# A change to a kernel

A Trainium2 kernel in Tile. Each change is traced through the code before it is run; then its result is given, and at the end why.

## The inputs

From the reference program:

~~~python
D_MODEL = 1024
BATCH = 1
SEQ = 512
DEPTH = 2
RWKV_HEADS = 8
RWKV_HEAD_DIM = 64
RWKV_DIM = RWKV_HEADS * RWKV_HEAD_DIM
DECAY_LORA = 64
ICLR_LORA = 64
GATE_LORA = 128
LNX_EPS = 64e-5
MLA_HEADS = 8
QK_NOPE_DIM = 64
QK_ROPE_DIM = 32
V_HEAD_DIM = 64
Q_LORA_RANK = 256
KV_LORA_RANK = 128
ROPE_THETA = 10000.0
Q_BLOCK = 128
NEG_INF = -1e30
FFN_DIM = 2816
CONV_WIDTH = 3
NORM_EPS = 1e-6
MAX_POS_OFFSET = 1024
SHIFT_COLS = 3 * RWKV_DIM + DECAY_LORA + ICLR_LORA + GATE_LORA
MLA_COLS = Q_LORA_RANK + KV_LORA_RANK + QK_ROPE_DIM
GATE_COLS = 2 * D_MODEL
IN_COLS = SHIFT_COLS + MLA_COLS + GATE_COLS
kernel_name = 'hybrid_rwkv7_mla_convffn'
~~~

The reference program's inputs, by name, type and shape:

~~~text
x: float32 [1, 512, 1024]
positions: int32 [1, 512]
attn_norm: float32 [2, 1024]
w_in: float32 [2, 1024, 4256]
mu_shift: float32 [2, 1792]
decay_base: float32 [2, 512]
w_decay_up: float32 [2, 64, 512]
iclr_base: float32 [2, 512]
w_iclr_up: float32 [2, 64, 512]
w_gate_up: float32 [2, 128, 512]
k_k: float32 [2, 512]
k_a: float32 [2, 512]
r_k: float32 [2, 8, 64]
lnx_w: float32 [2, 512]
lnx_b: float32 [2, 512]
w_out_rwkv: float32 [2, 512, 1024]
q_norm: float32 [2, 256]
w_q_up: float32 [2, 256, 768]
kv_norm: float32 [2, 128]
w_kv_up: float32 [2, 128, 1024]
w_out_mla: float32 [2, 512, 1024]
w_out: float32 [2, 1024, 1024]
ffn_norm: float32 [2, 1024]
w_ffn_up: float32 [2, 1024, 5632]
conv_w: float32 [2, 3, 2816]
conv_b: float32 [2, 2816]
w_ffn_down: float32 [2, 2816, 1024]
final_norm: float32 [1024]
~~~

## The kernel

This version passes the check below. Parts that the changes do not touch are left out, as marked.

~~~python
import math
from contextlib import ExitStack, contextmanager
import numpy as np
import concourse.bass as bass
import concourse.tile as tile
from concourse import mybir
F32 = mybir.dt.float32
F32R = mybir.dt.float32r
I32 = mybir.dt.int32
AF = mybir.ActivationFunctionType
ALU = mybir.AluOpType
PSUM = bass.MemoryType.PSUM
DRAM = bass.MemoryType.DRAM
D = 1024
S = 512
DEPTH = 2
HEADS = 8
FFN = 2816
KT = D // 128
FT = FFN // 128
NORM_EPS = 1e-6
LNX_EPS = 64e-5
ATT_SCALE = 96.0 ** -0.5
CDEC = math.exp(-0.5)
VEC = {}
# ... lines 26 to 31 left out
NVEC = _n
C_ID, C_BLK, C_ONE, C_MASK, C_CAUS = 0, 128, 256, 384, 640
C_COL = 1152
COLS = ["invf1", "frac1", "ph1", "sg1", "invf2", "frac2", "ph2", "sg2"]
C_MH = C_COL + len(COLS)
NCONST = C_MH + 32
# ... lines 38 to 53 left out
    inv = np.power(10000.0, -np.arange(0, 32, 2) / 32.0).astype(np.float32)
# ... lines 55 to 63 left out
def _blocks(w):
    k, m = w.shape
    return w.reshape(k // 128, 128, m // 128, 128).transpose(2, 0, 1, 3).reshape(-1, 128, 128)
_W_IN_RWKV = ([np.r_[1664:1792], np.r_[1536:1664]]
              + [np.r_[b + 128 * p:b + 128 * p + 128] for p in range(4) for b in (512, 0, 1024)])
_W_IN_GATE = [np.r_[2208 + 128 * i:2208 + 128 * i + 128] for i in range(16)]
_pe = np.r_[2176:2208]
_sw = np.r_[2192:2208, 2176:2192]
_W_IN_MLA = [np.r_[1792:1920], np.r_[1920:2048], np.r_[2048:2176], np.concatenate([_pe, _pe, _sw, _sw])]
GATES = (range(2, 4), range(4, 6), range(6, 9), range(9, 12), range(12, 16), range(0, 2))
_W_OUT_ORDER = ([(m, k) for m in range(3) for k in range(6)] + [(m, k) for m in range(3) for k in range(6, 8)]
# ... lines 75 to 78 left out
    def tiles(idx):
        if not idx:
            return np.zeros((0, 128, 128), np.float32)
        return _blocks(np.concatenate([w[:, i] for i in idx], axis=1))
    out.append(tiles(_W_IN_RWKV[:2]).reshape(2, 8, 128, 128).transpose(1, 0, 2, 3).reshape(16, 128, 128))
    out.append(tiles([_W_IN_GATE[i] for i in GATES[5]]))
# ... lines 85 to 90 left out
    out.append(tiles([_W_IN_GATE[i] for i in GATES[4]]))
# ... lines 92 to 107 left out
NUNIT = (14 + 1 + 16 + 4 + 2 + 1 + 4 + 4 + 8 + 2 * FT + FT)
NUNITS = DEPTH * NUNIT
HELD = 3
def prep(inputs):
    a = {k: np.asarray(v) for k, v in inputs.items()}
    ws = np.concatenate([_stream(a, l) for l in range(DEPTH)], 0)
    assert ws.shape[0] == NUNITS * 8
    ws = np.ascontiguousarray(ws.reshape(NUNITS, 8, 128, 128).transpose(0, 2, 1, 3)).reshape(NUNITS, 128, 1024)
    vec = np.zeros((128, DEPTH * NVEC), np.float32)
    for l in range(DEPTH):
        for name, (o, n) in VEC.items():
            src = {"mu": "mu_shift"}.get(name, name)
            v = a[src] if src == "final_norm" else a[src][l]
            v = v.reshape(-1)
            if name == "mu":
                v = v[np.concatenate(_W_IN_RWKV)]
            vec[:, l * NVEC + o:l * NVEC + o + n] = v.reshape(n, 128).T
    x = np.ascontiguousarray(a["x"][0].T).reshape(KT, 128, S)
    pos = np.ascontiguousarray(a["positions"].reshape(1, S))
    return {"in_x": x, "in_pos": pos, "in_w": ws, "in_vec": vec, "in_const": _consts()}
def build(ctx, tc, x, pos, wst, vecd, constd, out):
    nc = tc.nc
    V, A, G, PE = nc.vector, nc.scalar, nc.gpsimd, nc.tensor
    def pool(**kw):
        return tc.tile_pool(reuse_waits="tile", **kw)
    cp = ctx.enter_context(pool(name="const", bufs=1))
    wp = ctx.enter_context(pool(name="wts", bufs=2))
    xp = ctx.enter_context(pool(name="xop", bufs=16))
# ... lines 136 to 138 left out
    def accs(name, bufs):
        with pool(name=name, bufs=bufs, space=PSUM) as p:
            accp.append(p)
            yield
            accp.pop()
    dp = ctx.enter_context(pool(name="dram", bufs=1, space=DRAM))
    vec = cp.tile([128, DEPTH * NVEC], F32, name="vec")
    nc.scalar.dma_start(vec, vecd)
    cst = cp.tile([128, NCONST], F32, name="cst")
    ident = cst[:, C_ID:C_ID + 128]
# ... lines 149 to 151 left out
    mhalf = cst[:, C_MH:C_MH + 32]
    col = {n: cst[:, C_COL + i:C_COL + i + 1] for i, n in enumerate(COLS)}
    def vc(l, name, i=0, n=1):
        o = l * NVEC + VEC[name][0] + i
        return vec[:, o:o + n]
    state = {"next": 0}
    ready = []
    def parts(r, hi, lo):
        A.copy(hi, r)
        V.tensor_tensor(lo, r, hi.bitcast(F32), ALU.subtract)
        return hi, lo
    def produce():
        u = state["next"]
        state["next"] = u + 1
        raw = wp.tile([128, 1024], F32, name="raw", tag="raw", bufs=2)
        nc.sync.dma_start(raw, wst[u])
        if u >= NUNITS - HELD:
            tag = "xa" if u < NUNITS - 1 else "xb"
            ready.append([parts(raw[:, c:c + 512], *[xp.tile([128, 512], F32R, name=n, tag=tag, bufs=8)
                                                     for n in ("whi", "wlo")]) for c in (0, 512)])
        else:
            hi, lo = [wp.tile([128, 1024], F32R, name=n, tag=n, bufs=2) for n in ("whi", "wlo")]
            ready.append([parts(raw, hi, lo)])
    def unit():
        while len(ready) < 2 and state["next"] < NUNITS:
            produce()
        return ready.pop(0)
    class Blocks:
        def __init__(self):
            self.cur, self.i = None, 8
        def get(self):
            if self.i == 8:
                self.cur, self.i = unit(), 0
            n = 8 // len(self.cur)
            hi, lo = self.cur[self.i // n]
            c = self.i % n * 128
            self.i += 1
            return hi[:, c:c + 128], lo[:, c:c + 128]
        def whole(self):
            assert self.i == 8
            return unit()[0]
    W = Blocks()
    def mm3(ps, w, xx, first, last):
        PE.matmul(ps, w[0], xx[0], start=first, stop=False)
        PE.matmul(ps, w[0], xx[1], start=False, stop=False)
        PE.matmul(ps, w[1], xx[0], start=False, stop=last)
    def wtile(ops):
        ps = acc()
        for i, o in enumerate(ops):
            mm3(ps, W.get(), o, i == 0, i == len(ops) - 1)
        return ps
    class Part:
        def __init__(self, ops, end):
            self.ops, self.end, self.i, self.ps = ops, end, 0, None
        def go(self, n=8):
            if self.i == 0:
                self.ps = acc()
            for _ in range(min(n, len(self.ops) - self.i)):
                mm3(self.ps, W.get(), self.ops[self.i], self.i == 0, self.i == len(self.ops) - 1)
                self.i += 1
                if self.i == len(self.ops):
                    self.end(self.ps)
    def acc():
        return accp[-1].tile([128, 512], F32, name="acc", tag="acc")
    def split(pool, src, scale, tag, bufs=None):
        hi = pool.tile([128, 512], F32R, name="hi", tag=tag, bufs=bufs)
        lo = pool.tile([128, 512], F32R, name="lo", tag=tag, bufs=bufs)
        if scale is None:
            A.copy(hi, src)
            V.tensor_tensor(lo, src, hi.bitcast(F32), ALU.subtract)
        else:
            A.activation(hi, src, AF.Copy, scale=scale)
            V.scalar_tensor_tensor(lo, src, scale, hi.bitcast(F32), ALU.mult, ALU.subtract)
        return hi, lo
    def xsplit(src, scale, m):
        return split(xp, src, scale, "xa" if m < 4 else "xb", 8)
    def stat():
        return accp[-1].tile([128, 512], F32, name="stat", tag="stat", bufs=2)
    def rsqrt_tok(ps, n, eps, js=range(4), pool=sm, tag="nsq", bufs=1):
        v = rsqrt_col(ps, n, eps, js)
        w = pool.tile([128, 512], F32, name="nw", tag=tag, bufs=bufs)
        a, b = js[0], js[-1] + 1
        A.copy(w[:, 128 * a:128 * b].rearrange("p (j n) -> p j n", n=128),
               v[:, a:b, None].to_broadcast([128, b - a, 128]))
        return w
    def rsqrt_col(ps, n, eps, js=range(4)):
        v = sm.tile([128, 8], F32, name="nv", tag="nv", bufs=2)
        a, b = js[0], js[-1] + 1
        V.tensor_scalar(v[:, a:b], ps[:, a:b], 1.0 / n, eps, ALU.mult, ALU.add)
        G.tensor_tensor(v[:, 4 + a:4 + b], v[:, a:b], mhalf[:, a:b], ALU.pow)
        return v[:, 4:8]
    def spread(w, mul, out, pst, js=range(4)):
        pb = pst()
        for j in js:
            PE.transpose(pb[:, 128 * j:128 * j + 128], w[:, 128 * j:128 * j + 128], ident)
        if out is None:
            return pb
        if mul is None:
            A.copy(out, pb)
        else:
            V.tensor_tensor(out, pb, mul, ALU.mult)
        return out
    def tok_sums(ps, sq, js=range(4)):
        sq = sq if isinstance(sq, list) else [sq]
        for j in js:
            for i, t in enumerate(sq):
                PE.matmul(ps[:, j:j + 1], t[:, 128 * j:128 * j + 128], ones[:, 0:1], start=i == 0, stop=i == len(sq) - 1)
    class Norm:
        def __init__(self, eng=None):
            self.acc, self.eng = None, eng or G
        def add(self, h, hp=None, cols=slice(0, 512)):
            if self.acc is None:
                self.acc = sm.tile([128, 512], F32, name="nacc", tag="nacc", bufs=1)
                A.activation(self.acc, h, AF.Square)
            else:
                sq = hp.tile([128, 512], F32, name="sq", tag="sq", bufs=4) if hp else \
                    sm.tile([128, 512], F32, name="nsq", tag="nsq", bufs=1)
                A.activation(sq[:, cols], h[:, cols], AF.Square)
                self.eng.tensor_tensor(self.acc[:, cols], self.acc[:, cols], sq[:, cols], ALU.add)
        def sums(self, pst=stat):
            ps = pst()
            tok_sums(ps, self.acc)
            self.w = rsqrt_tok(ps, float(D), NORM_EPS)
        def rstd(self, pst=stat):
            return spread(self.w, None, sm.tile([128, 512], F32, name="rstd", tag="rstd", bufs=1), pst)
    def last_sums(nrm, sq, js):
        ps = stat()
        tok_sums(ps, [nrm.acc, sq], js)
        return rsqrt_tok(ps, float(D), NORM_EPS, js, pool=xp, tag="xb", bufs=8)
# ... lines 281 to 302 left out
    gate_d = dp.tile([16, 128, 512], F32, name="gate_d")
    rgate_d = dp.tile([4, 128, 512], F32, name="rgate_d")
    bl_d = dp.tile([4, 128, 512], F32, name="bl_d")
    rope_d = dp.tile([2, 128, 512], F32, name="rope_d")
    h_d = dp.tile([KT, 128, 512], F32, name="h_d")
    der = []
    def derive():
        for l in range(DEPTH):
            d = cp.tile([128, 40], F32, name=f"der{l}")
            V.tensor_scalar(d[:, 0:4], vc(l, "decay_base", 0, 4), 0.5, None, ALU.mult)
            V.tensor_scalar(d[:, 4:8], vc(l, "iclr_base", 0, 4), 0.5, None, ALU.mult)
            V.tensor_scalar(d[:, 8:12], vc(l, "k_k", 0, 4), -1.0, None, ALU.mult)
            V.tensor_scalar(d[:, 12:16], vc(l, "k_a", 0, 4), 0.5, None, ALU.mult)
            V.tensor_scalar(d[:, 16:20], vc(l, "k_a", 0, 4), -0.5, 1.0, ALU.mult, ALU.add)
            V.tensor_scalar(d[:, 20:34], vc(l, "mu", 0, 14), -1.0, 1.0, ALU.mult, ALU.add)
            der.append(d)
    def load_x(hp):
        hs = []
        ops = []
        for m in range(KT):
            if m % 4 == 0:
                raw, hi, lo = [wp.tile([128, 1024], F32R if n != "raw" else F32, name=n, tag=n, bufs=2)
# ... lines 325 to 329 left out
            h = hp.tile([128, 512], F32, name="h", tag="h", bufs=8)
# ... lines 331 to 340 left out
    def mixer(l, ops, nrm, wks):
        with ExitStack() as mx:
            wk = wks.enter_context(pool(name=f"wk{l}", bufs=1))
            AM = wk.tile([128, 8, 8, 128], F32, name="AM")
            AR = [wk.tile([128, 8, 128], F32, name=f"AR{p}") for p in range(4)]
            BT = [wk.tile([128, 8, 128], F32, name=f"BT{p}") for p in range(4)]
            Z = wk.tile([128, 4, 2, 512], F32, name="Z")
            PC = wk.tile([128, 8, 4], F32, name="PC")
            AMu = AM.rearrange("p h (c e) n -> p (h c) (e n)", e=2)
            with pool(name=f"ta{l}", bufs=2) as ta, pool(name=f"pa{l}", bufs=2, space=PSUM) as pa, \
                    accs(f"accA{l}", 3):
                def T(name):
                    return ta.tile([128, 512], F32, name=name, tag="T", bufs=7)
                def TL(name):
                    return ta.tile([128, 520], F32, name=name, tag="TL", bufs=3)
                def mtile():
                    return pa.tile([128, 512], F32, name="m", tag="m", bufs=5)
                def shifted(idx, name, ps=None):
                    if ps is None:
                        ps = wtile(ops)
                    cur = ta.tile([128, 512], F32, name="cur", tag="cur", bufs=2)
                    V.tensor_tensor(cur, ps, rstd, ALU.mult)
                    o = ta.tile([128, 512], F32, name=name, tag="sh", bufs=6)
                    A.activation(o, cur, AF.Copy, scale=der[l][:, 20 + idx:21 + idx])
                    V.scalar_tensor_tensor(o[:, 1:512], cur[:, 0:511], vc(l, "mu", idx), o[:, 1:512], ALU.mult, ALU.add)
                    return o
                d0 = ta.tile([128, 520], F32, name="d0", bufs=1)
                nc.sync.dma_start(d0, constd[:, C_D1:C_D1 + 520])
                def gate(i, pool=ta):
                    ps = wtile(ops)
                    gg = pool.tile([128, 512], F32, name="gg", tag="gg", bufs=2)
                    V.tensor_tensor(gg, ps, rstd, ALU.mult)
                    gate_out(i, gg)
                def gate_end(i, gg):
                    V.tensor_tensor(gg, gg, rstd, ALU.mult)
                    gate_out(i, gg)
                def gate_out(i, gg):
                    A.activation(gg, gg, AF.Tanh, scale=0.5)
                    nc.sync.dma_start(gate_d[i], gg)
                raws = []
                def raw_end(ps):
                    gg = ta.tile([128, 512], F32, name="gg", tag="gg", bufs=2)
                    A.copy(gg, ps)
                    raws.append(gg)
# ... lines 385 to 405 left out
                for p in range(4):
                    ps = mtile()
                    mm3(ps, [w[:, 512 + 128 * p:640 + 128 * p] for w in lor], gh, True, True)
                    gt = ta.tile([128, 512], F32, name="gt", tag="gg", bufs=2)
# ... lines 410 to 413 left out
                for j in range(2):
                    t = ta.tile([128, 512], F32R, name=f"lw{j}", bufs=1)
                    G.tensor_copy(t, lor[j][:, 0:512].bitcast(F32))
                    lw.append(t)
                def pair(p):
# ... lines 419 to 434 left out
                    L = TL("L")
# ... lines 436 to 439 left out
                    P = z
# ... lines 441 to 455 left out
                    n8 = ta.tile([128, 16], F32, name="n8", bufs=2)
# ... lines 457 to 468 left out
                    BK = ta.tile([128, 8, 128], F32, name="BK", tag="BK", bufs=2)
# ... lines 470 to 476 left out
                    BKb = ta.tile([128, 8, 128], F32, name="BKb", tag="BK", bufs=2)
# ... lines 478 to 533 left out
            def sc(name="sc"):
                return pb.tile([128, 512], F32, name=name, tag="sc", bufs=2)
            def xyt():
                return pb.tile([128, 2, 512], F32, name="xy", tag="xy")
            def rows(c):
                return (64, 0) if c % 2 == 0 else (0, 64)
            order = ExitStack()
            order.enter_context(tc.manual_schedule(engines={PE.engine}))
            with pool(name=f"ti{l}", bufs=2) as ti:
                DX = ti.tile([128, 32, 32], F32, name="DX", tag="dx", bufs=1)
                X = ti.tile([128, 32, 32], F32, name="X", bufs=1)
                T11 = ti.tile([128, 32, 32], F32, name="T11", bufs=1)
# ... lines 546 to 549 left out
                for s in range(1, 31):
                    tm = ti.tile([128, 256], F32, name="tm", tag="tm", bufs=2)
# ... lines 552 to 557 left out
                T22 = ti.tile([128, 32, 32], F32, name="T22", tag="dx", bufs=1)
                V.transpose(T22.rearrange("p u t -> p t u"), X)
                def back(e):
                    for r0, c0, hf in quad:
                        if (r0 < 64) == bool(e):
                            A.copy(AMu[r0:r0 + 32, :, c0:c0 + 32], T22[r0:r0 + 32])
                back(0)
                tabs = []
                for i in range(2):
                    t = ti.tile([128, 512], F32, name="tab", bufs=2)
# ... lines 568 to 570 left out
                def lat_end(ps):
                    i = len(lat)
                    o = (tl if i < 3 else ti).tile([128, 512], F32, name=f"lat{i}", bufs=1)
                    V.tensor_tensor(o, ps, rstd, ALU.mult)
                    lat.append(o)
                    if i < 3:
                        sq.append(ti.tile([128, 512], F32, name="lsq", tag="lsq", bufs=3))
                        A.activation(sq[i], o, AF.Square)
                def a_ak_v(i):
                    ps = xyt()
                    for hd in range(8):
                        for e in range(2):
                            ur, vr = rows(e)
                            PE.matmul(ps[ur:ur + 64, e, 64 * hd:64 * hd + 64], AM[vr:vr + 64, hd, 2 * i + e, ur:ur + 64],
                                      Z[vr:vr + 64, i, e, 64 * hd:64 * hd + 64], start=True, stop=True, tile_position=(vr, ur))
                    for e in range(2):
                        ur, vr = rows(e)
                        A.copy(Z[ur:ur + 64, i, e, :], ps[ur:ur + 64, e, :])
                def lsum(i, t, n):
                    ssq = sc()
                    tok_sums(ssq, t)
                    return rsqrt_tok(ssq, n, NORM_EPS, pool=ti, tag="lsq", bufs=3)
                def gpart(i):
                    def end(ps):
                        gg = tl.tile([128, 512], F32, name="gg", tag="gg", bufs=2)
                        V.tensor_tensor(gg, ps, rstd, ALU.mult)
                        gate_out(i, gg)
                    return Part(ops, end)
# ... lines 599 to 606 left out
                kp = tl.tile([128, 512], F32, name="kp", bufs=1)
                k2 = ti.tile([128, 512], F32, name="k2", tag="lsq", bufs=3)
# ... lines 609 to 611 left out
                rq = tl.tile([128, 512], F32, name="rq", bufs=1)
                spread(w0, tabs[1], rq, sc)
                a_ak_v(1)
                rk = ti.tile([128, 512], F32, name="rk", tag="lsq", bufs=3)
                spread(w1, None, rk, sc)
                V.scalar_tensor_tensor(lat[2], lat[2], vc(l, "kv_norm"), rk, ALU.mult, ALU.mult)
                parts4[4].go(4)
# ... lines 619 to 624 left out
                for b in range(2):
                    ps = sc()
                    for u in range(16 * b, 16 * b + 16):
                        for r0, c0 in half:
                            PE.matmul(ps[r0 + 32:r0 + 64, 32 * (u % 16):32 * (u % 16) + 32],
                                      AMu[r0:r0 + 32, u, c0 + 32:c0 + 64], T11[r0:r0 + 32, u, :],
                                      start=True, stop=True, tile_position=(r0, r0 + 32))
                    Q = ti.tile([128, 16, 32], F32, name="Q", tag="Q", bufs=2)
                    for r0, c0 in half:
# ... lines 634 to 636 left out
                for b in range(2):
                    ps = sc()
                    for u in range(16 * b, 16 * b + 16):
                        for r0, c0 in half:
                            PE.matmul(ps[r0:r0 + 32, 32 * (u % 16):32 * (u % 16) + 32], Qs[b][r0 + 32:r0 + 64, u % 16, :],
                                      T22[r0 + 32:r0 + 64, u, :], start=True, stop=True, tile_position=(r0 + 32, r0))
                    pss.append(ps)
                for r0, c0 in half:
                    for b in range(2):
                        (V.tensor_copy if b else A.copy)(AMu[r0:r0 + 32, 16 * b:16 * b + 16, c0 + 32:c0 + 64],
                                                         pss[b][r0:r0 + 32, :].rearrange("p (u s) -> p u s", s=32))
                back(1)
                parts4[6].go(2)
            with pool(name=f"tb{l}", bufs=2) as tb:
                def MT(name, tag, bufs=3):
                    return tb.tile([128, 512], F32, name=name, tag=tag, bufs=bufs)
                oops = []
                def attention(yops, ow):
                    while parts4[7].i < 8:
                        parts4[6 if parts4[6].i < 8 else 7].go(1)
                        yield
                    qops = [split(xp, lat[i], vc(l, "q_norm", i), "xa", 8) for i in range(2)]
                    kvop = split(xp, lat[2], None, "xa", 8)
                    wkv = W.whole()
                    lk = []
                    for j in range(2):
                        t = tb.tile([128, 512], F32R, name=f"lk{j}", bufs=1)
                        G.tensor_copy(t, wkv[j][:, 0:512].bitcast(F32))
                        lk.append(t)
                    Vt = tb.tile([128, 4, 512], F32, name="Vt", bufs=1)
                    for b in range(4):
                        ps = acc()
                        for j, (a, w) in enumerate(((0, 0), (1, 0), (0, 1))):
                            PE.matmul(ps, kvop[a][:, 128 * b:128 * b + 128], wkv[w][:, 512:1024], start=j == 0, stop=j == 2)
                        A.copy(Vt[:, b, :], ps)
                        yield
                    qs, ks = {}, {}
                    def project(p):
                        psk = acc()
                        mm3(psk, [w[:, 128 * p:128 * p + 128] for w in lk], kvop, True, True)
                        ks[p] = []
                        for hh in range(2):
                            K = MT("K", "qk", 8)
                            A.copy(K[0:64, :], psk[64 * hh:64 * hh + 64, :])
                            G.tensor_copy(K[64:128, :], kp[64:128, :])
                            ks[p].append(K)
                        yield
                        qs[p] = []
                        for hh in range(2):
                            psq = acc()
                            for j in range(2):
                                mm3(psq, W.get(), qops[j], j == 0, j == 1)
                                if j == 0:
                                    yield
                            q = MT("q", "qk", 8)
                            V.tensor_tensor(q, psq, rq, ALU.mult)
                            qs[p].append(q)
                            yield
                    Ps, PTs, po = {}, {}, {}
                    def scores(p, b):
                        n = 128 * (b + 1)
                        sps = [sc(), sc()]
                        for hh in range(2):
                            PE.matmul(sps[hh][:, 0:n], qs[p][hh][:, 128 * b:128 * b + 128], ks[p][hh][:, 0:n],
                                      start=True, stop=True)
                        Ps[p, b] = []
                        for hh in range(2):
                            P = MT("P", "P", 4)
                            mn = tb.tile([128, 4], F32, name="mn", bufs=6)
                            V.tensor_tensor_reduce(out=P[:, 0:n], in0=sps[hh][:, 0:n],
                                                   in1=cst[:, C_CAUS + 512 - n:C_CAUS + 512], scale=-ATT_SCALE,
                                                   scalar=1e30, op0=ALU.add, op1=ALU.min, accum_out=mn[:, 0:1])
                            A.activation(P[:, 0:n], P[:, 0:n], AF.Exp, bias=mn[:, 0:1], scale=-1.0, accum_out=mn[:, 1:2])
                            V.reciprocal(mn[:, 2:3], mn[:, 1:2])
                            A.activation(P[:, 0:n], P[:, 0:n], AF.Copy, scale=mn[:, 2:3])
                            Ps[p, b].append(P)
                    def turned(p, b, hh):
                        n = 128 * (b + 1)
                        pt = pb.tile([128, 512], F32, name="pt", tag="pt")
                        for kb in range(b + 1):
                            PE.transpose(pt[:, 128 * kb:128 * kb + 128], Ps[p, b][hh][:, 128 * kb:128 * kb + 128], ident)
                        PT = MT("PT", "PT", 4)
                        (A.copy if b % 2 else V.tensor_copy)(PT[:, 0:n], pt[:, 0:n])
                        PTs.setdefault((p, b), []).append(PT)
                    def values(p, b):
                        if b == 0:
                            po[p] = pb.tile([128, 512], F32, name="po", tag="po")
                        for kb in range(b + 1):
                            for hh in range(2):
                                hd = 2 * p + hh
                                PE.matmul(po[p][64 * hh:64 * hh + 64, 128 * b:128 * b + 128], Vt[:, kb, 64 * hd:64 * hd + 64],
                                          PTs[p, b][hh][:, 128 * kb:128 * kb + 128], start=kb == 0, stop=kb == b,
                                          tile_position=(0, 64 * hh))
                        if b == 3:
                            oops.append(split(xp, po[p], None, "xb", 8))
                    yield from project(0)
                    steps = [(p, b) for p in range(4) for b in range(4)]
                    for t in range(18):
                        if t < 16:
                            p, b = steps[t]
                            if b == 0:
                                extra = project(p + 1) if p < 3 else ow()
                            scores(p, b)
                            yield
                        for _ in range(2 if b < 3 else 3):
                            if next(extra, 0) is None:
                                yield
                        if 0 < t < 17:
                            turned(*steps[t - 1], 0)
                        if t > 1:
                            values(*steps[t - 2])
                        if 0 < t < 17:
                            yield
                            turned(*steps[t - 1], 1)
                        yield
                yops = []
                def ow():
                    for part in firsts:
                        for _ in range(4):
                            part.go(1)
                            yield
                def ow_end(ps):
                    m = len(gas)
                    ga = AM[:, m, 0:4, :].rearrange("p c n -> p (c n)")
                    nc.sync.dma_start(ga, gate_d[m])
                    V.scalar_tensor_tensor(ga, ga, 1.0, ps, ALU.add, ALU.mult)
                    gas.append(ga)
                gas = []
                firsts = [Part(yops, ow_end) for _ in range(4)]
                att = attention(yops, ow)
                def filler(n):
                    for _ in range(n):
                        next(att, None)
                St = [None]
                for c in range(8):
                    i, e = divmod(c, 2)
                    ur, vr = rows(c)
                    xy = xyt()
                    if c:
                        for p in range(4):
                            for hh in range(2):
                                k0 = 64 * hh
                                PE.matmul(xy[ur:ur + 64, hh, 64 * p:64 * p + 64], AR[p][k0:k0 + 64, c, ur:ur + 64],
                                          St[c][k0:k0 + 64, p, :], start=True, stop=True, tile_position=(k0, ur))
                        xs = tl.tile([128, 4, 2, 64], F32, name="xs", bufs=1)
                        V.tensor_tensor(xs[ur:ur + 64], xy[ur:ur + 64, :, 0:256].rearrange("p h (q i) -> p q h i", i=64),
                                        Z[ur:ur + 64, i, e, :].rearrange("p (q h i) -> p q h i", h=2, i=64), ALU.add)
                        xs = xs.rearrange("p q h i -> p (q h) i")
                        filler(2)
                    else:
                        xs = Z[:, i, e, :].rearrange("p (h i) -> p h i", i=64)
                    for hd in range(8):
                        PE.matmul(xy[ur:ur + 64, hd % 2, 256 + 64 * (hd // 2):320 + 64 * (hd // 2)], AM[ur:ur + 64, hd, c, ur:ur + 64],
                                  xs[ur:ur + 64, hd, :], start=True, stop=True, tile_position=(ur, ur))
                    V.tensor_copy(Z[ur:ur + 64, i, e, :].rearrange("p (q h i) -> p q h i", h=2, i=64),
                                  xy[ur:ur + 64, :, 256:512].rearrange("p h (q i) -> p q h i", i=64))
                    filler(2)
                    if c < 7:
                        for p in range(4):
                            for hh in range(2):
                                hd = 2 * p + hh
                                PE.matmul(xy[64 * hh:64 * hh + 64, 0, 64 * p:64 * p + 64], BT[p][:, c, 64 * hh:64 * hh + 64],
                                          Z[:, i, e, 64 * hd:64 * hd + 64], start=True, stop=True, tile_position=(0, 64 * hh))
                        Sn = tl.tile([128, 4, 64], F32, name="St", tag="St", bufs=7)
                        ps = xy[:, 0, 0:256].rearrange("p (q i) -> p q i", i=64)
                        if c:
                            tmp = tl.tile([128, 4, 64], F32, name="tmp", tag="tmp", bufs=1)
                            G.tensor_tensor(tmp, St[c], PC[:, c, :, None].to_broadcast([128, 4, 64]), ALU.mult)
                            V.tensor_tensor(Sn, ps, tmp, ALU.add)
                        else:
                            V.tensor_copy(Sn, ps)
                        St.append(Sn)
                        filler(1)
                def chunk_out(i):
                    xy = xyt()
                    for p in range(4):
                        for e, hh in ((0, 0), (1, 1), (0, 1), (1, 0)):
                            c = 2 * i + e
                            ur, vr = rows(e)
                            k0 = 64 * hh
                            if c:
                                PE.matmul(xy[vr:vr + 64, hh, 64 * p:64 * p + 64], AR[p][k0:k0 + 64, c, vr:vr + 64],
                                          St[c][k0:k0 + 64, p, :], start=p == 0, stop=False, tile_position=(k0, vr))
                    for hh in range(2):
                        for p in range(4):
                            for e in range(2):
                                c = 2 * i + e
                                ur, vr = rows(e)
                                hd = 2 * p + hh
                                PE.matmul(xy[vr:vr + 64, hh, 64 * p:64 * p + 64], AM[:, hd, c, vr:vr + 64],
                                          Z[:, i, e, 64 * hd:64 * hd + 64], start=c == 0 and p == 0, stop=p == 3,
                                          tile_position=(0, vr))
                    A.copy(Z[:, i, 0, :].rearrange("p (q h i) -> p q h i", h=2, i=64),
                           xy[:, :, 0:256].rearrange("p h (q i) -> p q h i", i=64))
                def group_norm(i):
                    Y = Z[:, i, 0, :].rearrange("p (h i) -> p h i", i=64)
                    s2 = Z[:, i, 1, :].rearrange("p (h i) -> p h i", i=64)
                    mu = tb.tile([128, 24], F32, name="mu", bufs=4)
                    V.tensor_reduce(mu[:, 0:8], Y, mybir.AxisListType.X, ALU.add)
                    V.tensor_scalar(mu[:, 0:8], mu[:, 0:8], 1.0 / 64, None, ALU.mult)
                    V.tensor_tensor(Y, Y, mu[:, 0:8, None].to_broadcast([128, 8, 64]), ALU.subtract)
                    A.activation(s2, Y, AF.Square)
                    V.tensor_reduce(mu[:, 8:16], s2, mybir.AxisListType.X, ALU.add)
                    V.tensor_scalar(mu[:, 8:16], mu[:, 8:16], 1.0 / 64, LNX_EPS, ALU.mult, ALU.add)
                    G.tensor_tensor(mu[:, 16:24], mu[:, 8:16], mhalf[:, 0:8], ALU.pow)
                    return mu[:, 16:24]
                def group_scale(i, gr):
                    Y = Z[:, i, 0, :].rearrange("p (h i) -> p h i", i=64)
                    G.tensor_tensor(Y, Y, gr[:, :, None].to_broadcast([128, 8, 64]), ALU.mult)
                def yop(ps, p):
                    for i in range(4):
                        PE.transpose(ps[:, 128 * i:128 * i + 128], Z[:, i, 0, 128 * p:128 * p + 128], ident)
                    bl = tb.tile([128, 512], F32, name="bl", tag="yl", bufs=2)
                    nc.sync.dma_start(bl, bl_d[p])
                    gt = tb.tile([128, 512], F32, name="rg", tag="yl", bufs=2)
                    nc.sync.dma_start(gt, rgate_d[p])
                    V.scalar_tensor_tensor(bl, ps, vc(l, "lnx_w", p), bl, ALU.mult, ALU.add)
                    V.tensor_tensor(bl, bl, gt, ALU.mult)
                    yops.append(split(xp, bl, None, "xa", 8))
                for i in range(4):
                    chunk_out(i)
                    filler(2)
                grs = []
                for i in range(4):
                    grs.append(group_norm(i))
                for i, gr in enumerate(grs):
                    group_scale(i, gr)
                filler(6)
                for p in range(0, 4, 2):
                    ps = xyt()
                    yop(ps[:, 0, :], p)
                    yop(ps[:, 1, :], p + 1)
                    filler(2)
                for _ in att:
                    pass
# ... lines 872 to 874 left out
                for m in range(4, KT):
                    ow_end(wtile(yops))
        return oops, gas
    for l in range(DEPTH):
        if l == 0:
# ... lines 880 to 883 left out
        wks = ExitStack()
        oops, gas = mixer(l, ops, nrm, wks)
        with pool(name=f"h{l + 1}", bufs=8, side="right") as hp, accs(f"accC{l}", 6):
            with pool(name=f"mg{l}", bufs=16, side="right") as mp:
                mops = []
                gbs = []
                for m in range(KT + 1):
                    if m < KT:
                        pb = wtile(oops)
                        gb = mp.tile([128, 512], F32, name="gb", tag="gl", bufs=4)
                        nc.sync.dma_start(gb, gate_d[8 + m])
                        V.scalar_tensor_tensor(gb, gb, 1.0, pb, ALU.add, ALU.mult)
                        V.tensor_tensor(gb, gb, gas[m], ALU.add)
                        gbs.append(gb)
                    if m:
                        mops.append(split(mp, gbs[m - 1], 0.5, "mop", 16))
                wks.close()
                hs, fops = [], []
                nrm = Norm()
                outs = {}
                for m, k in _W_OUT_ORDER:
# ... lines 905 to 910 left out
                    res = mp.tile([128, 512], F32, name="res", tag="gl", bufs=4)
                    nc.sync.dma_start(res, x[m] if l == 0 else h_d[m])
                    h = hp.tile([128, 512], F32, name="h", tag="h", bufs=8)
                    V.tensor_tensor(h, ps, res, ALU.add)
# ... lines 915 to 917 left out
            with pool(name=f"ff{l}", bufs=44) as fp:
                hops = []
                first = []
                with tc.manual_schedule(engines={PE.engine}):
                    first.append(wtile(fops))
                    for n in range(3):
                        part = Part(fops, first.append)
                        part.go(4 if n == 0 else 8)
                        if n == 0:
                            nrm.sums()
                            part.go(4)
                            rstd = nrm.rstd()
                for i in range(FT):
                    pg = first[2 * i] if i < 2 else wtile(fops)
                    u = fp.tile([128, 528], F32, name="u", tag="ft", bufs=7)
                    V.memset(u[:, 0:2], 0.0)
                    V.tensor_tensor(u[:, 2:514], pg, rstd, ALU.mult)
                    c = fp.tile([128, 528], F32, name="c", tag="ft", bufs=7)
                    cc = c[:, 0:512]
                    A.activation(cc, u[:, 2:514], AF.Identity, bias=vc(l, "conv_b", i), scale=vc(l, "conv_w", 2 * FT + i))
                    V.scalar_tensor_tensor(cc, u[:, 1:513], vc(l, "conv_w", FT + i), cc, ALU.mult, ALU.add)
                    V.scalar_tensor_tensor(cc, u[:, 0:512], vc(l, "conv_w", i), cc, ALU.mult, ALU.add)
                    A.activation(cc, cc, AF.Gelu)
                    G.tensor_tensor(cc, cc, rstd, ALU.mult)
                    pv = first[2 * i + 1] if i < 2 else wtile(fops)
                    V.tensor_tensor(cc, cc, pv, ALU.mult)
                    hops.append(split(fp, cc, None, "hid", 44))
                nrm = Norm(V)
                nops = []
                last = l + 1 == DEPTH
                for m in range(KT - last):
                    ps = wtile(hops)
                    V.tensor_tensor(hs[m], hs[m], ps, ALU.add)
                    nrm.add(hs[m])
                    if last:
                        A.activation(hs[m], hs[m], AF.Copy, scale=vc(l, "final_norm", m))
                    else:
                        nops.append(xsplit(hs[m], vc(l + 1, "attn_norm", m), m))
                        nc.sync.dma_start(h_d[m], hs[m])
                ops = nops
                if last:
                    m = KT - 1
                    ws = [W.get() for _ in range(FT)]
                    with tc.manual_schedule(engines={PE.engine}):
                        for f in range(2):
# ... lines 963 to 965 left out
                            for k in range(FT):
                                mm3(ps[:, c], ws[k], [o[:, c] for o in hops[k]], k == 0, k == FT - 1)
                                if f and k == 3:
                                    rs0 = last_sums(nrm, sq, range(2))
                                if f and k == 12:
                                    rs0 = spread(rs0, None, None, stat, range(2))
                            V.tensor_tensor(hs[m][:, c], hs[m][:, c], ps[:, c], ALU.add)
                            sq = sm.tile([128, 512], F32, name="sq7", tag="nsq", bufs=1)
                            A.activation(sq[:, c], hs[m][:, c], AF.Square)
                            A.activation(hs[m][:, c], hs[m][:, c], AF.Copy, scale=vc(l, "final_norm", m))
                        tk = [[acc(), acc()] for _ in js]
                        def turn(i):
                            for j in range(2):
                                PE.transpose(tk[j][i // 4][:, 128 * (i % 4):128 * (i % 4) + 128],
                                             hs[i][:, 256 + 128 * j:384 + 128 * j], ident)
                        for i in range(6):
                            turn(i)
# ... lines 983 to 990 left out
                    for j in range(2):
                        for i in range(2):
                            o = fp.tile([128, 528], F32, name="o", tag="ft", bufs=7)[:, 0:512]
                            if i:
                                A.activation(o, tk[j][i], AF.Copy, scale=v[:, 2 + j:3 + j])
                            else:
                                V.tensor_scalar(o, tk[j][i], v[:, 2 + j:3 + j], None, ALU.mult)
                            nc.sync.dma_start(out[1][:, 1024 * j + 512 * i:1024 * j + 512 * i + 512], o)
def kernel(**inputs):
    import concourse.bacc as _bacc
    import concourse.tile as _tile
    from concourse.bass_utils import run_bass_kernel_spmd as _run
    arrays = prep(inputs)
    nc = _bacc.Bacc("TRN2", target_bir_lowering=False, num_devices=1, dynamic_dma_scratch_size=1024)
    args = [nc.dram_tensor(n, a.shape, mybir.dt.from_np(a.dtype), kind="ExternalInput").ap() for n, a in arrays.items()]
    args.append(nc.dram_tensor("out_0_dram", (2, 128, 2048), F32, kind="ExternalOutput").ap())
    with _tile.TileContext(nc) as tc:
# ... lines 1008 to 1015 left out
~~~

## The check

Each version is built for the chip and then run in the instruction-level simulator with its race detector on. The run must end, and the outputs must be finite and agree with the reference within bounds. A version can fail by a data race, a semaphore race, a deadlock, NaN or inf, wrong values, a read of memory that it has not written, or a refusal by the build. The simulator fills memory that was never written with NaN and refuses most reads of bytes that still belong to an earlier tile. Tile gives a tile its slot at its first write; tiles of one tag take their slots in the order in which the code first writes them, while other ready work may be reordered; a deadlock over slots is found when the kernel is built.

## Change 1, to the kernel above

~~~diff
--- before.py
+++ after.py
@@ -676,7 +676,7 @@
                         mm3(psk, [w[:, 128 * p:128 * p + 128] for w in lk], kvop, True, True)
                         ks[p] = []
                         for hh in range(2):
-                            K = MT("K", "qk", 8)
+                            K = MT("K", "qk", 7)
                             A.copy(K[0:64, :], psk[64 * hh:64 * hh + 64, :])
                             G.tensor_copy(K[64:128, :], kp[64:128, :])
                             ks[p].append(K)
@@ -688,11 +688,11 @@
                                 mm3(psq, W.get(), qops[j], j == 0, j == 1)
                                 if j == 0:
                                     yield
-                            q = MT("q", "qk", 8)
+                            q = MT("q", "qk", 7)
                             V.tensor_tensor(q, psq, rq, ALU.mult)
                             qs[p].append(q)
                             yield
-                    Ps, PTs, po = {}, {}, {}
+                    Ps, PTs, po, sums = {}, {}, {}, {}
                     def scores(p, b):
                         n = 128 * (b + 1)
                         sps = [sc(), sc()]
@@ -700,15 +700,17 @@
                             PE.matmul(sps[hh][:, 0:n], qs[p][hh][:, 128 * b:128 * b + 128], ks[p][hh][:, 0:n],
                                       start=True, stop=True)
                         Ps[p, b] = []
+                        if b == 0:
+                            sums[p] = tb.tile([128, 16], F32, name="ls", bufs=2)
                         for hh in range(2):
                             P = MT("P", "P", 4)
-                            mn = tb.tile([128, 4], F32, name="mn", bufs=6)
+                            mn = tb.tile([128, 1], F32, name="mn", bufs=6)
+                            j = 2 * b + hh
                             V.tensor_tensor_reduce(out=P[:, 0:n], in0=sps[hh][:, 0:n],
                                                    in1=cst[:, C_CAUS + 512 - n:C_CAUS + 512], scale=-ATT_SCALE,
                                                    scalar=1e30, op0=ALU.add, op1=ALU.min, accum_out=mn[:, 0:1])
-                            A.activation(P[:, 0:n], P[:, 0:n], AF.Exp, bias=mn[:, 0:1], scale=-1.0, accum_out=mn[:, 1:2])
-                            V.reciprocal(mn[:, 2:3], mn[:, 1:2])
-                            A.activation(P[:, 0:n], P[:, 0:n], AF.Copy, scale=mn[:, 2:3])
+                            A.activation(P[:, 0:n], P[:, 0:n], AF.Exp, bias=mn[:, 0:1], scale=-1.0,
+                                         accum_out=sums[p][:, j:j + 1])
                             Ps[p, b].append(P)
                     def turned(p, b, hh):
                         n = 128 * (b + 1)
@@ -728,7 +730,20 @@
                                           PTs[p, b][hh][:, 128 * kb:128 * kb + 128], start=kb == 0, stop=kb == b,
                                           tile_position=(0, 64 * hh))
                         if b == 3:
-                            oops.append(split(xp, po[p], None, "xb", 8))
+                            o = MT("o", "R", 2)
+                            A.copy(o, po[p])
+                            V.tensor_tensor(o, o, inv[p], ALU.mult)
+                            oops.append(split(xp, o, None, "xb", 8))
+                    inv = {}
+                    def inverse(p):
+                        V.reciprocal(sums[p][:, 8:16], sums[p][:, 0:8])
+                        r = MT("r", "R", 2)
+                        G.tensor_copy(r.rearrange("p (j i) -> p j i", i=64), sums[p][:, 8:16, None].to_broadcast([128, 8, 64]))
+                        return r
+                    def inverse_rows(p, r):
+                        inv[p] = pb.tile([128, 512], F32, name="pt", tag="pt")
+                        for b in range(4):
+                            PE.transpose(inv[p][:, 128 * b:128 * b + 128], r[:, 128 * b:128 * b + 128], ident)
                     yield from project(0)
                     steps = [(p, b) for p in range(4) for b in range(4)]
                     for t in range(18):
@@ -743,11 +758,18 @@
                                 yield
                         if 0 < t < 17:
                             turned(*steps[t - 1], 0)
-                        if t > 1:
+                        if t > 1 and t % 4 != 1:
                             values(*steps[t - 2])
+                        elif t > 4:
+                            late = steps[t - 2]
                         if 0 < t < 17:
                             yield
                             turned(*steps[t - 1], 1)
+                        if t and t % 4 == 0:
+                            r = inverse(t // 4 - 1)
+                        if t > 1 and t % 4 == 1:
+                            inverse_rows(t // 4 - 1, r)
+                            values(*late)
                         yield
                 yops = []
                 def ow():
@@ -767,6 +789,44 @@
                 def filler(n):
                     for _ in range(n):
                         next(att, None)
+                def chunk_out(i):
+                    ps = sc("co").rearrange("p (h n) -> p h n", h=2)
+                    begun = set()
+                    def put(e, hh, p, w, x, pos, last):
+                        ur, vr = rows(e)
+                        PE.matmul(ps[vr:vr + 64, hh, 64 * p:64 * p + 64], w, x, start=e not in begun, stop=last,
+                                  tile_position=(pos, vr))
+                        begun.add(e)
+                    for p in range(4):
+                        for e, hh in ((0, 0), (1, 1), (0, 1), (1, 0)):
+                            c, k0 = 2 * i + e, 64 * hh
+                            vr = rows(e)[1]
+                            if c:
+                                put(e, hh, p, AR[p][k0:k0 + 64, c, vr:vr + 64], St[c][k0:k0 + 64, p, :], k0, False)
+                    for hh in range(2):
+                        for p in range(4):
+                            for e in range(2):
+                                vr = rows(e)[1]
+                                hd = 2 * p + hh
+                                put(e, hh, p, AM[:, hd, 2 * i + e, vr:vr + 64], Z[:, i, e, 64 * hd:64 * hd + 64], 0,
+                                    hh == 1 and p == 3)
+                    A.copy(Z[:, i, 0, :].rearrange("p (q h i) -> p q h i", h=2, i=64),
+                           ps.rearrange("p h (q i) -> p q h i", i=64))
+                def group_norm(i):
+                    Y = Z[:, i, 0, :].rearrange("p (h i) -> p h i", i=64)
+                    s2 = Z[:, i, 1, :].rearrange("p (h i) -> p h i", i=64)
+                    mu = tb.tile([128, 24], F32, name="mu", bufs=4)
+                    V.tensor_reduce(mu[:, 0:8], Y, mybir.AxisListType.X, ALU.add)
+                    V.tensor_scalar(mu[:, 0:8], mu[:, 0:8], 1.0 / 64, None, ALU.mult)
+                    V.tensor_tensor(Y, Y, mu[:, 0:8, None].to_broadcast([128, 8, 64]), ALU.subtract)
+                    A.activation(s2, Y, AF.Square)
+                    V.tensor_reduce(mu[:, 8:16], s2, mybir.AxisListType.X, ALU.add)
+                    V.tensor_scalar(mu[:, 8:16], mu[:, 8:16], 1.0 / 64, LNX_EPS, ALU.mult, ALU.add)
+                    G.tensor_tensor(mu[:, 16:24], mu[:, 8:16], mhalf[:, 0:8], ALU.pow)
+                    return mu[:, 16:24]
+                def group_scale(i, gr):
+                    Y = Z[:, i, 0, :].rearrange("p (h i) -> p h i", i=64)
+                    G.tensor_tensor(Y, Y, gr[:, :, None].to_broadcast([128, 8, 64]), ALU.mult)
                 St = [None]
                 for c in range(8):
                     i, e = divmod(c, 2)
@@ -782,7 +842,12 @@
                         V.tensor_tensor(xs[ur:ur + 64], xy[ur:ur + 64, :, 0:256].rearrange("p h (q i) -> p q h i", i=64),
                                         Z[ur:ur + 64, i, e, :].rearrange("p (q h i) -> p q h i", h=2, i=64), ALU.add)
                         xs = xs.rearrange("p q h i -> p (q h) i")
-                        filler(2)
+                        if c in (2, 4, 6):
+                            chunk_out(c // 2 - 1)
+                            gr = group_norm(c // 2 - 1)
+                            group_scale(c // 2 - 1, gr)
+                        else:
+                            filler(2)
                     else:
                         xs = Z[:, i, e, :].rearrange("p (h i) -> p h i", i=64)
                     for hd in range(8):
@@ -807,42 +872,6 @@
                             V.tensor_copy(Sn, ps)
                         St.append(Sn)
                         filler(1)
-                def chunk_out(i):
-                    xy = xyt()
-                    for p in range(4):
-                        for e, hh in ((0, 0), (1, 1), (0, 1), (1, 0)):
-                            c = 2 * i + e
-                            ur, vr = rows(e)
-                            k0 = 64 * hh
-                            if c:
-                                PE.matmul(xy[vr:vr + 64, hh, 64 * p:64 * p + 64], AR[p][k0:k0 + 64, c, vr:vr + 64],
-                                          St[c][k0:k0 + 64, p, :], start=p == 0, stop=False, tile_position=(k0, vr))
-                    for hh in range(2):
-                        for p in range(4):
-                            for e in range(2):
-                                c = 2 * i + e
-                                ur, vr = rows(e)
-                                hd = 2 * p + hh
-                                PE.matmul(xy[vr:vr + 64, hh, 64 * p:64 * p + 64], AM[:, hd, c, vr:vr + 64],
-                                          Z[:, i, e, 64 * hd:64 * hd + 64], start=c == 0 and p == 0, stop=p == 3,
-                                          tile_position=(0, vr))
-                    A.copy(Z[:, i, 0, :].rearrange("p (q h i) -> p q h i", h=2, i=64),
-                           xy[:, :, 0:256].rearrange("p h (q i) -> p q h i", i=64))
-                def group_norm(i):
-                    Y = Z[:, i, 0, :].rearrange("p (h i) -> p h i", i=64)
-                    s2 = Z[:, i, 1, :].rearrange("p (h i) -> p h i", i=64)
-                    mu = tb.tile([128, 24], F32, name="mu", bufs=4)
-                    V.tensor_reduce(mu[:, 0:8], Y, mybir.AxisListType.X, ALU.add)
-                    V.tensor_scalar(mu[:, 0:8], mu[:, 0:8], 1.0 / 64, None, ALU.mult)
-                    V.tensor_tensor(Y, Y, mu[:, 0:8, None].to_broadcast([128, 8, 64]), ALU.subtract)
-                    A.activation(s2, Y, AF.Square)
-                    V.tensor_reduce(mu[:, 8:16], s2, mybir.AxisListType.X, ALU.add)
-                    V.tensor_scalar(mu[:, 8:16], mu[:, 8:16], 1.0 / 64, LNX_EPS, ALU.mult, ALU.add)
-                    G.tensor_tensor(mu[:, 16:24], mu[:, 8:16], mhalf[:, 0:8], ALU.pow)
-                    return mu[:, 16:24]
-                def group_scale(i, gr):
-                    Y = Z[:, i, 0, :].rearrange("p (h i) -> p h i", i=64)
-                    G.tensor_tensor(Y, Y, gr[:, :, None].to_broadcast([128, 8, 64]), ALU.mult)
                 def yop(ps, p):
                     for i in range(4):
                         PE.transpose(ps[:, 128 * i:128 * i + 128], Z[:, i, 0, 128 * p:128 * p + 128], ident)
@@ -853,15 +882,9 @@
                     V.scalar_tensor_tensor(bl, ps, vc(l, "lnx_w", p), bl, ALU.mult, ALU.add)
                     V.tensor_tensor(bl, bl, gt, ALU.mult)
                     yops.append(split(xp, bl, None, "xa", 8))
-                for i in range(4):
-                    chunk_out(i)
-                    filler(2)
-                grs = []
-                for i in range(4):
-                    grs.append(group_norm(i))
-                for i, gr in enumerate(grs):
-                    group_scale(i, gr)
-                filler(6)
+                chunk_out(3)
+                group_scale(3, group_norm(3))
+                filler(10)
                 for p in range(0, 4, 2):
                     ps = xyt()
                     yop(ps[:, 0, :], p)
@@ -1001,7 +1024,7 @@
     import concourse.tile as _tile
     from concourse.bass_utils import run_bass_kernel_spmd as _run
     arrays = prep(inputs)
-    nc = _bacc.Bacc("TRN2", target_bir_lowering=False, num_devices=1, dynamic_dma_scratch_size=1024)
+    nc = _bacc.Bacc("TRN2", target_bir_lowering=False, num_devices=1, dynamic_dma_scratch_size=512)
     args = [nc.dram_tensor(n, a.shape, mybir.dt.from_np(a.dtype), kind="ExternalInput").ap() for n, a in arrays.items()]
     args.append(nc.dram_tensor("out_0_dram", (2, 128, 2048), F32, kind="ExternalOutput").ap())
     with _tile.TileContext(nc) as tc:
~~~

### Trace

1. The hunks, in order.
- a. `K` and `q` on tag "qk": bufs 8 becomes 7.
- b. `scores`: new tile `sums[p]` ("ls", [128,16], bufs 2); `mn` shrinks to [128,1]; Exp accumulates into `sums[p][:, j]`; the per-row rescale of `P` is removed.
- c. `values` at b == 3: `o` (tag "R", bufs 2) receives `po[p]` times `inv[p]`. New `inverse` writes `r` ("R"); `inverse_rows` writes `inv[p]` (PSUM, tag "pt").
- d. Step loop: `values` at t % 4 == 1 moves behind `turned(..., 1)` and `inverse_rows`.
- e. `chunk_out` now writes one `sc("co")` tile viewed as [128, 2, 256] instead of `xyt()` [128, 2, 512]; `start` follows `begun`.
- f. `chunk_out`, `group_norm`, `group_scale` for i = 0..2 move into the chunk loop at c = 2, 4, 6; the tail keeps i = 3 and `filler(10)`.
- g. `dynamic_dma_scratch_size` 1024 becomes 512.

2. Seven "qk" slots. Pair p holds K0, K1, q0, q1. `project(p + 1)` writes K0', K1', q0' into slots 5 to 7. The eighth tile, q1', needs the slot of K0(p), last read by `scores(p, 3)`. `project` has five yields. The loop calls `next(extra, 0)` twice for each b < 3: calls 1 and 2 at b = 0 (K tiles, then q0 with j = 0), calls 3 and 4 at b = 1 (q0 written, q1 with j = 0), call 5 at b = 2. Call 5 runs the j = 1 matmuls and `V.tensor_tensor(q, psq, rq, ALU.mult)` for hh = 1. So q1' is written in program order after `scores(p, 2)` and before `scores(p, 3)`.

3. Does that write close a cycle? The manual schedule names only `{PE.engine}`, so the VectorE write of q1' can be held until `scores(p, 3)` has read K0. What `scores(p, 3)` needs comes first: two "sc" slots, freed by the reduces of `scores(p, 2)` or, for p = 0, one of them by the `A.copy` of `chunk_out(3)`, all of which precede the held write. The TensorE work before it is `turned(p, 1)` and `values(p, 0)`, neither reading q1'. `psq` stays occupied until the write; the bufs of that `acc` pool are left out. At b = 3 the generator is spent and takes no new `acc()`. No cycle shows in the printed lines; a slot deadlock at build stays possible through unseen counts.

4. The sums. `j = 2 * b + hh` covers columns 0 to 7 over b = 0..3. `inverse(t // 4 - 1)` runs at t = 4, 8, 12, 16, after `scores(p, 3)` at t = 3, 7, 11, 15, so all eight columns are written before the reciprocal. At t = 4 `sums[0]` and `sums[1]` are both live, which matches bufs 2. Column 64·j + i of `r` is 128·b + 64·hh + i. The transpose of block b puts 1/sum of token t at partition 64·hh + i, column 128·b + t, the layout of `po[p][64 * hh:64 * hh + 64, 128 * b:...]`. The product is the normalised output. `G.tensor_copy` touches SBUF only, and `V.tensor_tensor(o, o, inv[p])` has one PSUM input.

5. The late step. At t = 5, `late = steps[3] = (0, 3)`; at t = 17, `steps[15] = (3, 3)` with `r` from t = 16. At t = 1 neither branch fires. "PT" has 4 slots: at t = 5 the pairs (0,3) and (1,0) are live, four tiles, and `values(0, 3)` runs before t = 6 needs another. "R": `r(p)` and `o(p)` take the two slots; `r(p)` is freed by the transposes and `o(p)` by `split` before the next pair. `inv[p]` takes a "pt" slot after the copy out of `turned(1, 0, 1)` and is released by the multiply, whose inputs all precede the next `turned` on TensorE. These counts fit.

6. Accumulation bits in the new `chunk_out`. The tile is 512 fp32 per partition, one 2 KiB bank; hh = 0 is columns 0 to 255, hh = 1 columns 256 to 511. e = 0 writes partitions 0 to 63, e = 1 partitions 64 to 127. The Trainium skill, "PSUM — Partial Sum Buffer", states that a first matmul clears the bits of the bank on the quadrants it writes, and later matmuls overwrite where the bit is clear. One `start` per e gives that. For i = 0, e = 0 is skipped in the first loop and begins at hh = 0, p = 0 of the second. Every column range is overwritten once, then added to. The values would be right if the writes did not overlap in time.

7. Do different row tiles now write one bank together? For i = 1, p = 0 the first loop issues, back to back:
- (e 0, hh 0): position (0, 0), partitions 0 to 63, columns 0 to 63;
- (e 1, hh 1): position (64, 64), partitions 64 to 127, columns 256 to 319;
- (e 0, hh 1): position (64, 0), partitions 0 to 63, columns 256 to 319;
- (e 1, hh 0): position (0, 64), partitions 64 to 127, columns 0 to 63.
The first and third share bank and quadrants 0 and 1, with row tiles 0 and 64; the second and fourth do so on quadrants 2 and 3. In the old code `xy[:, hh, ...]` started 512 fp32 apart, so each hh, hence each row tile, had its own bank. For i = 0, only e = 1 runs: (64, 64) then (0, 64), adjacent, both on partitions 64 to 127 of one bank.

8. Is anything ordering them? They write disjoint columns, and only queue order joins them. The Trainium skill, "TensorE: Matmul & The Clock Gate", shows matmuls on different row groups starting about 4 ns apart and running concurrently; program-order start and end does not prevent overlap. The PSUM page states that two TensorE writes from different row tiles of one tiling mode into one bank and quadrant collide, and that software must keep them apart. Here each is 64 columns wide. The conflict first occurs in `chunk_out(0)`, at c = 2 of layer 0, on every schedule.

9. The moved calls. `chunk_out(0)` at c = 2 reads `Z[:, 0, 0]`, `Z[:, 0, 1]` and `St[1]`, written at c = 0 and 1. `group_norm(0)` then overwrites `Z[:, 0]`, which chunks 2 to 7 never read, since they use i ≥ 1. The shared "sc" tag gains a user released by `A.copy`. `ow()` starts at t = 12 and needs `yops`; the loop gives fillers 2+1, then 5, 3, 5, 3, 5, 3, 4, total 31, plus 10 makes 41, against 37 + 8 + 6 = 51 before, so attention is less advanced and `ow` is not met earlier.

10. Space and scratch. "qk" drops 2 KiB, "R" adds 4 KiB, "ls" is small; the total cannot be formed from the printed lines. All printed DMAs issue from `nc.sync` or `nc.scalar`; what a 512 scratch size permits, the Trainium skill does not say.

11. Ranking. The row-tile conflict of steps 7 and 8 is certain once the kernel runs. A slot deadlock from step 3 or a space refusal would come earlier, at build, but neither follows from printed lines. The forecast is a PSUM bank conflict in `chunk_out(0)`.

Verdict before the run: it fails with a data race (chance of passing: 10 in 100).

### Result

The version failed with a data race.

~~~text
PsumBankConflict: PSUM bank conflict (core 0): PE WRITE(co_2358) and the earlier PE WRITE(co_2358) both use PSUM bank 3, partitions 64-95, and nothing orders them: the earlier instruction is PE instruction #1257 and engine PE is only synchronized with PE instructions through #1245. PSUM collision: two Tensor Engine matmuls from different row tiles (stationary operands at SBUF partitions 64 and 0, tiling mode 64x64) write the same PSUM bank quadrant (partitions 64-127 and 64-127) without ordering. The PE array runs different row tiles of one tiling mode concurrently; on trn2 this is NRT error 1004 (PSUM_COLLISION) at 4 or more fp32 columns per matmul and silently wrong sums at 1-2 columns.
Prior Instruction I-2359 :  PE Matmult out=[dt.float32@co_2358_set+33024:[[512, 64], [1, 64]]] in=[dt.float32@St_2284_set+16384:[[256, 64], [1, 64]], dt.float32@AR0_201_set+65728:[[1024, 64], [1, 64]]] start_tensor_calc=True stop_tensor_calc=False tile_size=(64, 64) tile_position=(64, 64) 
Current Instruction I-2360 :  PE Matmult out=[dt.float32@co_2358_set+32768:[[512, 64], [1, 64]]] in=[dt.float32@St_2284_set:[[256, 64], [1, 64]], dt.float32@AR0_201_set+192:[[1024, 64], [1, 64]]] start_tensor_calc=False stop_tensor_calc=False tile_size=(64, 64) tile_position=(0, 64) 
~~~

## Trying a fix

Steps 7 and 8 found this fault: `co_2358` is `sc("co")` in `chunk_out(0)`. I-2359, row tile 64, starts 256 columns in (33024 against 32768); I-2360, row tile 0, follows, both on partitions 64 to 127. A repair needs one bank per hh, with `start` per (e, hh).

~~~diff
--- before.py
+++ after.py
@@ -791,11 +791,11 @@
                         next(att, None)
                 def chunk_out(i):
-                    ps = sc("co").rearrange("p (h n) -> p h n", h=2)
+                    ps = [sc("co") for _ in range(2)]
                     begun = set()
                     def put(e, hh, p, w, x, pos, last):
                         ur, vr = rows(e)
-                        PE.matmul(ps[vr:vr + 64, hh, 64 * p:64 * p + 64], w, x, start=e not in begun, stop=last,
+                        PE.matmul(ps[hh][vr:vr + 64, 64 * p:64 * p + 64], w, x, start=(e, hh) not in begun, stop=last,
                                   tile_position=(pos, vr))
-                        begun.add(e)
+                        begun.add((e, hh))
                     for p in range(4):
                         for e, hh in ((0, 0), (1, 1), (0, 1), (1, 0)):
@@ -810,7 +810,8 @@
                                 hd = 2 * p + hh
                                 put(e, hh, p, AM[:, hd, 2 * i + e, vr:vr + 64], Z[:, i, e, 64 * hd:64 * hd + 64], 0,
-                                    hh == 1 and p == 3)
-                    A.copy(Z[:, i, 0, :].rearrange("p (q h i) -> p q h i", h=2, i=64),
-                           ps.rearrange("p h (q i) -> p q h i", i=64))
+                                    p == 3)
+                    for hh in range(2):
+                        A.copy(Z[:, i, 0, :].rearrange("p (q h i) -> p q h i", h=2, i=64)[:, :, hh, :],
+                               ps[hh][:, 0:256].rearrange("p (q i) -> p q i", i=64))
                 def group_norm(i):
                     Y = Z[:, i, 0, :].rearrange("p (h i) -> p h i", i=64)
~~~

Row tiles 0 and 64 now write different banks, as in the old `xyt()` form, and each bank's first matmul per e clears its own bits. The tag "sc" has two slots, which `scores` already takes in pairs without a yield between; the two copies release them and no new PSUM is asked for. Taking both slots in the chunk loop could still close a cycle through left-out lines, and the moved group norm or late softmax scaling could hide another fault. Chance of passing: 84 in 100.

The patched version passed the check.

The run confirms that with one "sc" tile per `hh` no conflict is reported and the outputs agree; the patched version was not run on a chip. The patch cures the fault: the row tiles of the first loop keep separate banks, with no wait put between them. It gives up the single-slot form: `chunk_out` now fills both "sc" slots, half of each, so the next `scores` must wait for its copies. No other printed place needs the mend. "A repair needs one bank per hh" was too strict: real ordering between the two row tiles in one bank would also meet the rule.

## Why change 1 failed

The deciding rule comes from the message and from the Trainium skill, "PSUM — Partial Sum Buffer": different row tiles of one tiling mode run concurrently and must not write one bank quadrant together, and queue order alone does not keep them apart. The earlier kernel issued the same matmuls into `xy[vr:vr + 64, hh, ...]`, where each `hh` had its own bank. At 64 columns per matmul a chip would report the collision as an error, by both sources; that was not run.

The trace in hindsight. The cause was found correctly before the run. Steps 7 and 8 decided it, and both hold. On recount one sentence of step 6 is too wide: "Every column range is overwritten once, then added to" does not hold for i = 0, e = 0, whose ranges `if c:` leaves to the second loop, so they are written once and never added to. The forecast did not rest on it.

Step 3 left a slot deadlock open over the bufs of the `acc` pool, and step 10 left the space total unformed. The failing version was built and reached the simulator, so neither a slot deadlock nor a space refusal occurred. The patched version keeps seven "qk" slots, the deferred normalisation, the moved calls and the 512 scratch, and its pass supports steps 2 to 5 and 9 in the simulator only. Step 6's single-bank accumulation was not run to completion.

To carry over. When a change packs tiled matmul outputs from two PSUM banks into one, list each matmul's `tile_position` row, output partitions and bank, and check that no two different row tiles of one tiling mode write the same bank and quadrant with only queue order between them. Correct start flags and disjoint columns do not settle this.
